# A change to a kernel

A Trainium2 kernel in Tile. Each change is traced through the code before it is run; then its result is given, and at the end why.

## The inputs

From the reference program:

~~~python
D_MODEL = 1024
BATCH = 1
SEQ = 2048
DEPTH = 1
HEAD_DIM = 64
N_HEADS = D_MODEL // HEAD_DIM
N_SB_HEADS = N_HEADS // 2
N_CA_HEADS = N_HEADS - N_SB_HEADS
D_SB = N_SB_HEADS * HEAD_DIM
D_CA = N_CA_HEADS * HEAD_DIM
D_IN = 3 * D_SB + 3 * D_CA
D_FF = 4 * D_MODEL
CHUNK = 64
LEFT_CHUNKS = 8
BAND = (LEFT_CHUNKS + 1) * CHUNK
REL_CLIP = 128
N_REL = 2 * REL_CLIP + 1
Q_BLOCK = 128
EPS = 1e-6
NEG_INF = -1e30
kernel_name = "hybrid_stickbreak_chunkrel_adaln_encoder"
_drawn_inputs = setup_inputs
def setup_inputs(seed: int = 0) -> dict:
    key = jax.random.key(seed)
    ks = jax.random.split(key, 16)
    f32 = jnp.float32
    x = jax.random.normal(ks[0], (BATCH, SEQ, D_MODEL), f32)
    c = jax.random.normal(ks[1], (BATCH, D_MODEL), f32)
    g_norm1 = 1.0 + 0.01 * jax.random.normal(ks[2], (DEPTH, D_MODEL), f32)
    w_in = jax.random.normal(ks[3], (DEPTH, D_MODEL, D_IN), f32) * D_MODEL ** -0.5
    g_q = 1.0 + 0.01 * jax.random.normal(ks[4], (DEPTH, HEAD_DIM), f32)
    g_k = 1.0 + 0.01 * jax.random.normal(ks[5], (DEPTH, HEAD_DIM), f32)
    rel_bias = 0.1 * jax.random.normal(ks[6], (DEPTH, N_CA_HEADS, N_REL), f32)
    w_o = jax.random.normal(ks[7], (DEPTH, D_MODEL, D_MODEL), f32) * D_MODEL ** -0.5
    g_norm2 = 1.0 + 0.01 * jax.random.normal(ks[8], (DEPTH, D_MODEL), f32)
    w1 = jax.random.normal(ks[9], (DEPTH, D_MODEL, D_FF), f32) * D_MODEL ** -0.5
    w2 = jax.random.normal(ks[10], (DEPTH, D_FF, D_MODEL), f32) * D_FF ** -0.5
    w_ada = jax.random.normal(ks[11], (DEPTH, D_MODEL, 6 * D_MODEL), f32) * (0.5 * D_MODEL ** -0.5)
    b_ada = 0.01 * jax.random.normal(ks[12], (DEPTH, 6 * D_MODEL), f32)
    return {"x": x, "c": c, "g_norm1": g_norm1, "w_in": w_in, "g_q": g_q, "g_k": g_k,
            "rel_bias": rel_bias, "w_o": w_o, "g_norm2": g_norm2, "w1": w1, "w2": w2,
            "w_ada": w_ada, "b_ada": b_ada}
def setup_inputs(seed=0):
    import zlib
    import numpy as np
    out = dict(_drawn_inputs(seed))
    spreads = {}
    factors = {'g_norm1': 8.0, 'g_q': 8.0, 'g_k': 8.0, 'rel_bias': 8.0, 'g_norm2': 8.0, 'b_ada': 3.443}
    for name, (base, spread) in spreads.items():
        noise = np.random.default_rng([zlib.crc32(name.encode()), seed]).standard_normal(out[name].shape)
        drawn = base * np.exp(spread * noise) if base else spread * noise
        out[name] = __import__('jax').numpy.asarray(drawn.astype(out[name].dtype))
    for name, factor in factors.items():
        out[name] = (out[name] * factor).astype(out[name].dtype)
    return out
~~~

## The kernel

This version passes the check below. Parts that the changes do not touch are left out, as marked.

~~~python
from contextlib import ExitStack
from itertools import product
import concourse.bass as bass
import concourse.tile as tile
from concourse import mybir
from concourse.masks import make_identity
from concourse._compat import with_exitstack
F32 = mybir.dt.float32
F32R = mybir.dt.float32r
BF16 = mybir.dt.bfloat16
AF = mybir.ActivationFunctionType
ALU = mybir.AluOpType
# ... lines 13 to 24 left out
CW = 256
# ... lines 26 to 33 left out
class Banks:
    def __init__(self, *homes):
        self.homes = list(homes)
    def tile(self, shape, dtype, tag, name):
        pl, tag, bufs = self.homes.pop(0)
        self.homes.append((pl, tag, bufs))
        return pl.tile(shape, dtype, tag=tag, name=name, bufs=bufs)
class Later:
    def __init__(self):
        self.jobs = []
    def add(self, ticks, job):
        self.jobs.append([ticks, job])
# ... lines 46 to 52 left out
    def flush(self):
        while self.jobs:
            self.jobs.pop(0)[1]()
@with_exitstack
def encoder_kernel(ctx, tc, xs, c, g1, g2, w_in, w_first, w_rest, gqk, bias, w_o, w1, w2, w_ada, b_ada, out):
# ... lines 58 to 68 left out
    ring = ctx.enter_context(tc.tile_pool(name="ring", bufs=3))
    padr = ctx.enter_context(tc.tile_pool(name="padr", bufs=1, side="right"))
    padr.tile([P, 56], F32, tag="pad", name="padr")
    pz = ctx.enter_context(tc.tile_pool(name="pz", bufs=4, space=PSUM))
    zb, db = (pz, "z", 4), (pz, "ps", 2)
    dense = Banks(db)
    hx = ctx.enter_context(ExitStack())
    hxp = hx.enter_context(tc.tile_pool(name="hxp", bufs=KT))
    def scratch(name, shape, *counts):
        return {i: dram.tile(shape, F32, name=name + "_".join(map(str, i))) for i in product(*map(range, counts))}
# ... lines 79 to 105 left out
    def column(tag):
        small[tag].append(small[tag].pop(0))
# ... lines 108 to 168 left out
    def mm3(ps, st_hi, st_lo, mv_hi, mv_lo, first, last, more=False):
        pe.matmul(ps, st_hi, mv_hi, start=first, stop=False, skip_group_check=more)
# ... lines 171 to 181 left out
    def residual(g, n, ps, xr):
        dve.scalar_tensor_tensor(xr, ps, mod[:, 2 * KT + n : 2 * KT + n + 1], xr, op0=ALU.mult, op1=ALU.add)
        stores.append(lambda: sp.dma_start(scr_x[g, n], xr))
# ... lines 185 to 191 left out
    if True:
# ... lines 193 to 195 left out
        np_ = pa.enter_context(tc.tile_pool(name="np_", bufs=2))
# ... lines 197 to 220 left out
                raws[key, 0] = ring.tile([P, KT, CW], F32, tag="r8", name=f"wr{key[0]}_{p}")
                src = w_in[p]
            else:
                raws[key, m] = ring.tile([P, KT // 2, TB], F32, tag="r8", name=f"wr{key[0]}_{p}_{m}")
# ... lines 225 to 231 left out
        def weight_parts(key, m):
            f, p = key
            w = w_tile(f"{f}_{p}_{m}")
            wts.setdefault(key, []).append(w)
# ... lines 236 to 251 left out
        def pump():
            while coming and free[0]:
                weight_parts(*coming.pop(0))
        scales = []
        def scale_last():
            for x in scales:
                x[0] += 1
            while scales and scales[0][0] == 2:
                scales.pop(0)[1]()
        def stage(nm):
            return stp.tile([P, 2, TB], F32R, tag="st", name=f"st{nm}")
        def project(key, tb, ht, last):
# ... lines 264 to 284 left out
            for tt in range(4):
# ... lines 286 to 318 left out
                def scale(tt=tt, ps=ps, y=y):
                    q = stp.tile([P, TB], F32, tag="qh", name=f"qh{nm}_{tt}", bufs=6)
                    qh.append(q)
# ... lines 322 to 325 left out
                scales.append([0, scale])
# ... lines 327 to 335 left out
        def prepare_wo(n):
            raw = stp.tile([P, KT, P], F32, tag="bg", name=f"wo{n}", bufs=2)
            sp.dma_start(raw, w_o[n])
            def rest():
# ... lines 340 to 343 left out
            behind.add(4, rest)
        def prepare_bias(h):
            b = stp.tile([P, WIN], F32, tag="bg", name=f"b{h}", bufs=2)
            sp.dma_start(b, bias[h])
            def rest():
# ... lines 349 to 351 left out
            behind.add(4, rest)
# ... lines 353 to 359 left out
        def load_raws(*q):
            while loads and len(raws) - sum(len(wts.get(k, ())) >= (4 if k[1] < 4 else 4 * m + 4) for k, m in raws) < 3:
                load_raw(*loads.pop(0), *q)
# ... lines 363 to 371 left out
        def start_norm(tb, wait, more):
# ... lines 373 to 381 left out
            norms.add(wait, second)
# ... lines 383 to 393 left out
                return [hxp.tile([P, 2, TB], F32R, tag="hx", name=f"ht{tb}_{k}") for k in range(KT)]
# ... lines 395 to 409 left out
        first = (2, 0, 1)
        wraw, adas = [], {}
        def load_first(k):
            if k % 2 == 0:
                wraw.append(ring.tile([P, 2, 3, CW], F32, tag="r8", name=f"wf{k}"))
# ... lines 415 to 474 left out
        pss = [b.tile([P, TB], F32, tag="ps", name=f"pq{p}_3_{n}") for b, (p, n) in zip((pp, pp, pq) * 2, product(first, range(2)))]
# ... lines 476 to 486 left out
        for k in range(KT):
# ... lines 488 to 492 left out
            rest = norm_apply(0, xts[3][k], k, hts[3], np_, "a3") if k else None
            for j in ((KT + k + 1, k + 1) if k else (1,)) if k + 1 < KT else ():
                ada_column(j, adas[j])
                if rest:
                    rest = rest()
            if rest:
                rest()
# ... lines 500 to 508 left out
            if k == KT - 3:
                load_raw(*loads.pop(0), osp)
# ... lines 511 to 514 left out
            for m, p in enumerate(first):
# ... lines 516 to 523 left out
            for m, p in enumerate(first) if k < 2 else ():
# ... lines 525 to 530 left out
        for m, p in enumerate(first):
# ... lines 532 to 535 left out
        for i in range(NH):
            todo.insert(6 * i + 2, (1.8, lambda i=i: prepare_bias(i)))
            todo.insert(6 * i + 5, (4.4, lambda i=i: prepare_wo(i)))
# ... lines 539 to 563 left out
            if (job, n) == ((1, 6, 1), 3):
                end_norm(0, hts[0], KT // 2, KT)
            if (job, n) == ((1, 6, 0), 1):
                sp.dma_start(scr_h, whole[0].bitcast(F32))
        def run_job(n):
            nonlocal credit
            key, t = jobs[n][:2], jobs[n][2]
            last = n + 1 == len(jobs) or jobs[n + 1][:2] != key
            load_raws()
            if last and key != keys[-1]:
                after = keys[keys.index(key) + 1]
                coming.extend((after, m) for m in range(len(wts.get(after, ())), count[after]))
            bank = project(key, t, hts[t], last)
            for b in range(2 if key[1] < 4 else 4):
                hook(jobs[n], b)
                next(bank)
                behind.tick()
                norms.tick()
                later.tick()
                credit += (2.4 if key[0] else 1.65) if key[1] > 3 else 1.0 * key[0]
                while todo and credit > 0:
                    cost, job = todo.pop(0)
                    job()
                    credit -= cost
            for _ in bank:
                pass
            assert not coming
        for n in range(len(jobs) - 1):
            run_job(n)
        for _, job in todo:
            job()
        todo.clear()
        behind.flush()
        affine(1)
    er.close()
    ph = ctx.enter_context(ExitStack())
    if True:
        kp0 = ph.enter_context(tc.tile_pool(name="kp0", bufs=3, side="right"))
        zp = ph.enter_context(tc.tile_pool(name="zp", bufs=6, side="right"))
        zw = ph.enter_context(tc.tile_pool(name="zw", bufs=12, side="right"))
        ppo = ctx.enter_context(tc.tile_pool(name="ppo", bufs=2, space=PSUM))
        ab = (ppo, "acc", 2)
        ldq = osp
        sp = nc.sync
        def load_q(ca, h, g):
            q = kp0.tile([P, 2, TB], F32R, tag="q", name=f"q{ca}_{h}_{g}")
            r = (h % 2) * HD
            for dup in range(2):
                ldq.dma_start(q[dup * HD : (dup + 1) * HD, :, :].bitcast(F32), scr_q[ca, g, h // 2][r : r + HD])
            return q
        def load_k(ca, h, tb, n, nm):
            k = (kp1 if ca else kp0).tile([P, n * TB], F32R, tag=f"k{ca}", name=f"k{ca}_{h}_{nm}")
            r = (h % 2) * HD
            for i in range(n):
                for l in range(2):
                    ldq.dma_start(
                        k[l * HD : (l + 1) * HD, i * TB : (i + 1) * TB].bitcast(F32),
                        scr_k[ca, tb + i, h // 2][l, r : r + HD],
                    )
            return k
        def load_v(ca, h, tb, n, nm):
            v = (kp1 if ca else kp0).tile([P, n * TB // P, 2 * HD], F32R, tag=f"v{ca}", name=f"v{ca}_{h}_{nm}", bufs=3 if ca == 0 else 2)
            for i in range(n):
                ldq.dma_start(
                    v[:, i * 4 : i * 4 + 4].bitcast(F32),
                    scr_v[ca, tb + i, h // 4][h % 4],
                )
            return v
        def finish(u):
            r = (u.h % 2) * HD
            q = HD - r
            if u.h % 2 == 0:
                pend["o", u.g] = op.tile([P, TB], F32, tag="o", name=f"o{u.nm}")
            o = pend["o", u.g]
            tmp = op.tile([P, TB], F32, tag="otmp", name=f"otmp{u.nm}")
            rows = slice(r, r + HD)
            act.copy(tmp[rows, :], u.acc[q : q + HD, :])
            def rest():
                act.copy(o[rows, :], u.acc[rows, :])
                soon.append(add)
# ... lines 644 to 651 stand in the diff
            os = fp.tile([P, 2, TB], F32R, tag="st", name=f"os{u.nm}")
            split(os[:, 0, :], os[:, 1, :], o, pool)
            q = act if u is units[-1] else pool if u.ca and u.g == 0 else sp
            q.dma_start(scr_m[u.g, u.ca * 4 + u.h // 2], os.bitcast(F32))
            if u.ca and u.h == NH - 1 and u.g > 0:
                filler.append(Filler(outproj, u.g))
        pend = {}
        class Unit:
            def __init__(self, h, g, first, last):
                self.h, self.g, self.first, self.last = h, g, first, last
                self.nm = f"{self.ca}_{h}_{g}"
                self.ws = []
                self.wt = {}
            def transposes(self, j):
                kb, q0, q1 = self.blocks[j]
                nm = f"{self.nm}_{kb}"
                wt = pz.tile([P, TB], F32, tag="z", name=f"wt{nm}")
                for qi in range(q0, q1):
                    pe.transpose(wt[:, qi * P : (qi + 1) * P], self.weights(qi, kb), ident)
                self.wt[j] = wt
            def parts(self, j):
                kb, q0, q1 = self.blocks[j]
                nm = f"{self.nm}_{kb}"
                wt = self.wt[j]
                wh = wtp.tile([P, TB], F32R, tag="wth", name=f"wth{nm}")
                wl = wtp.tile([P, TB], F32R, tag="wtl", name=f"wtl{nm}")
                cols = slice(q0 * P, q1 * P)
                split(wh[:, cols], wl[:, cols], wt[:, cols])
                self.wt[j] = (wh, wl, cols, kb)
            def values(self, j):
                if j == 0 and self.first:
                    pend["acc"] = ppo.tile([P, TB], F32, tag="acc", name=f"acc{self.nm}")
                self.acc = pend["acc"]
                wh, wl, cols, kb = self.wt.pop(j)
                end = self.last and j == len(self.blocks) - 1
# ... lines 687 to 693 stand in the diff
                self.c = c
                super().__init__(h, g, c == g, c == NTB - 1)
                self.nm += f"_{c}"
                self.diag = c == g
                self.weight = 0.7 if self.diag else 1.0
                self.blocks = [(kb, 0, kb + 1 if self.diag else 4) for kb in (3, 2, 1, 0)]
            def load(self):
                if self.first:
                    pend["q"] = load_q(0, self.h, self.g)
                    pend["last"] = [None] * 4
                self.q = pend["q"]
                self.carry = pend["last"]
                self.k = self.shared("k", lambda: load_k(0, self.h, self.c, 1, f"{self.g}_{self.c}"))
            def load_values(self):
                self.v = self.shared("v", lambda: load_v(0, self.h, self.c, 1, f"{self.g}_{self.c}"))
            def shared(self, what, get):
                if self.g < 3:
                    pend[what] = get()
                return pend[what]
            def scores(self, qi):
                nm = f"{self.nm}_{qi}"
                c0 = qi * P if self.diag else 0
                n = TB - c0
                self.z = z = pz.tile([P, TB], F32, tag="z", name=f"z{nm}")
                qs = slice(qi * P, (qi + 1) * P)
                pe.matmul(z[:, :n], self.q[:, 0, qs], self.k[:, c0:], start=True, stop=False)
                pe.matmul(z[:, :n], self.q[:, 1, qs], self.k[:, c0:], start=False, stop=True)
            def soft1(self, qi):
                nm = f"{self.nm}_{qi}"
                c0 = qi * P if self.diag else 0
                n = TB - c0
                z = self.z
                w = zw.tile([P, TB], F32, tag="w", name=f"b{nm}")
                pt = zp.tile([P, TB + 1], F32, tag="p", name=f"p{nm}")
                act.activation(z[:, :n], z[:, :n], AF.Sigmoid, scale=-0.125)
                before = ones[:, 0:1] if self.diag else self.carry[qi]
                pool.tensor_copy(pt[:, 0:1], before)
                op, begin = (ALU.max, masked[:, :n]) if self.diag else (ALU.add, zero.to_broadcast([P, n]))
                dve.tensor_tensor_scan(
                    pt[:, 1 : n + 1], z[:, :n], begin, 1.0 if self.diag else before, op0=ALU.mult, op1=op,
                )
                pool.tensor_tensor(w[:, :n], pt[:, :n], pt[:, 1 : n + 1], op=ALU.subtract)
                self.carry[qi] = pt[:, n : n + 1]
                self.ws.append((w, c0))
            def soft2(self, qi):
                pass
            def weights(self, qi, kb):
                w, c0 = self.ws[qi]
                return w[:, kb * P - c0 : (kb + 1) * P - c0]
        class CA(Unit):
            ca = 1
            def __init__(self, h, g):
                super().__init__(h, g, True, True)
                self.weight = 0.9 * (1 if g < NTB - 1 else 0.75)
                self.nk = min(2 * TB, S - g * TB)
                self.tails = {}
                order = [3] + [kb for kb in (4, 2, 1, 0, 5, 6, 7) if kb < self.nk // P]
                self.blocks = [(kb, max(0, kb - 4), min(4, kb + 1)) for kb in order]
            def load(self):
                h, g, nk = self.h, self.g, self.nk
                self.q = load_q(1, h, g)
                if g == 3:
                    k, self.bt = pend["ca"]
                    self.k = k[:, TB:]
                    return
                self.k = load_k(1, h, g, nk // TB, f"{g}")
                self.bt = op.tile([P, WIN], F32, tag="bias", name=f"bias{h}_{g}", bufs=2)
                n = min(WIN, nk)
                sp.dma_start(self.bt[:, :n], scr_b[h,][:, :n])
                pend["ca"] = self.k, self.bt
            def load_values(self):
                if self.g == 3:
                    self.v = pend["cav"][:, TB // P :]
                    return
                self.v = pend["cav"] = load_v(1, self.h, self.g, self.nk // TB, f"{self.g}")
            def size(self, qi):
                n = min(WIN, self.nk - qi * P)
                return n, NEAR if n > TB else n
            def scores(self, qi):
                nm = f"{self.nm}_{qi}"
# ... lines 774 to 785 left out
            def tail(self, qi):
# ... lines 787 to 790 left out
                if n > hn:
                    m = column("m0")
                    t = self.tails.pop(qi)
                    dve.tensor_tensor_reduce(s[:, hn:n], t, self.bt[:, hn:n], -1.0, 3e38, ALU.add, ALU.min, m)
                self.sm[qi] = (s, m)
            def soft1(self, qi):
# ... lines 797 to 801 left out
                self.s, m = self.sm.pop(qi)
# ... lines 803 to 808 left out
            def soft2(self, qi):
# ... lines 810 to 815 left out
                self.ws.append(e)
# ... lines 817 to 819 left out
                first.append(scale)
            def weights(self, qi, kb):
                return self.ws[qi][:, (kb - qi) * P : (kb - qi + 1) * P]
        RESTS = {"wait": 1, "start": 0}
# ... lines 824 to 826 left out
        class Filler:
# ... lines 828 to 831 left out
            def fetch(self, n):
                while len(self.tiles) < n:
                    pl = (hx2, hxp, hxp)[turn[0] % 3]
                    turn[0] += 1
                    for k in range(len(self.tiles), len(self.tiles) + KT // 2):
                        t = pl.tile([P, 2, TB], F32R, tag="hx", name=f"fx{turn[0]}_{k}")
                        sp.dma_start(t.bitcast(F32), self.src(k))
                        self.tiles.append(t)
# ... lines 840 to 843 left out
            def load(self):
                if self.loaders:
                    self.ws.append(self.loaders.pop(0)())
            def first(self):
                while self.loaders:
# ... lines 849 to 854 left out
        def fill_qkv(self, tb, ht, pieces):
# ... lines 856 to 858 left out
                w = ring.tile([P, KT // 2, 2, CW], F32R, tag="r8", name=f"fw{tb}_{piece}_{i}")
# ... lines 860 to 863 left out
                    w = ring.tile([P, 2, 2, TB], F32R, tag="r8", name=f"fw{tb}_{piece}_{k}")
                else:
                    pl = (hx2, hxp, hxp)[turn[0] % 3]
                    w = pl.tile([P, 1, 2, TB], F32R, tag="hx", name=f"fv{tb}_{piece}_{k}")
# ... lines 868 to 879 left out
            for n, piece in enumerate(pieces[1:], 1):
# ... lines 881 to 887 left out
                for t, job in zip(times, loads(piece)):
                    plan.setdefault(t, []).append((n, job))
# ... lines 890 to 892 left out
            for got in self.first():
                parts[0].update(got)
            yield "wait" if tb == 0 else "start"
            for at, (n, j) in enumerate(banks):
# ... lines 897 to 901 left out
                for k in range(KT):
                    for m, job in plan.pop((at, k), ()):
# ... lines 904 to 913 left out
                def keep(piece=piece, j=j, ps=ps, nm=nm, last=last):
                    if piece not in wide:
                        st = fp.tile([P, 2, TB], F32R, tag="st", name=f"st{nm}")
                        act.copy(st[:, 0, :], ps)
                        halves = [(st[:, 0, :], st[:, 1, :], ps)]
                    else:
                        if j % 2 == 0:
                            svs[:] = [
                                fp.tile([P, NH // 2, 2, 2, HD], F32R, tag="st", name=f"sv{nm}_{hf}") for hf in range(2)
                            ]
                        halves = [
                            (
                                sv[:, :, j % 2, 0, :], sv[:, :, j % 2, 1, :],
                                ps[:, hf * CW : (hf + 1) * CW].rearrange("p (h d) -> p h d", d=HD),
                            )
                            for hf, sv in enumerate(svs)
                        ]
                        for hi, lo, half in halves:
                            act.copy(hi, half)
                    parts = list(svs)
                    def rest():
                        for hi, lo, half in halves:
                            dve.tensor_tensor(lo, half, hi.bitcast(F32), op=ALU.subtract)
                        if piece not in wide:
                            at = (0, tb, piece % 2 * 2 + j)
                            to = scr_k[at].rearrange("l d t -> d l t") if piece // 2 else scr_q[at]
                            sp.dma_start(to, st.bitcast(F32))
                        elif j % 2:
                            for hf, sv in enumerate(parts):
                                sp.dma_start(
                                    scr_v[piece // 6, tb, hf][:, :, j - 1 : j + 1, :].rearrange("h p t e -> p h (t e)"),
                                    sv.rearrange("p h t l d -> p h (t l d)").bitcast(F32),
                                )
                        if last:
                            have.add((piece, tb))
                    soon.append(rest)
                keep.bank = True
                yield keep
        def outproj(self, g):
            def load(n):
                w = ring.tile([P, 2, KT, P], F32R, tag="r8", name=f"ow{g}_{n}")
# ... lines 955 to 959 left out
            ws = self.first()
            rx = load_residual(g, 0, xrp)
            yield "wait"
            for n in range(KT):
                w, xr = ws.pop(0), rx
                if g == 1:
                    resident[n] = w
                if n + 2 < KT:
                    ws.append(load(n + 2))
# ... lines 969 to 980 left out
        def finish_row(g, n, ps, xr):
            residual(g, n, ps, xr)
            if g < 2 and drain:
                return
            stores.pop()()
            if g < 2:
                return
            def square():
                sq = rows[g] if n == 0 else op.tile([P, TB], F32, tag="otmp", name=f"sq{g}_{n}")
                act.activation(sq, xr, AF.Square)
                if n:
                    soon.append(lambda: add(sq))
            def add(sq):
                pool.tensor_tensor(rows[g], rows[g], sq, op=ALU.add)
                if n == KT - 1:
                    later.add(14 if g == 3 else 3, second)
            def second():
                pv = norm_columns(dense, rows[g], f"m{g}")
                def powers():
                    y = norm_powers(op, pv, f"m{g}")
                    later.add(2, lambda: spread(y))
                later.add(1, powers)
            def spread(y):
                dg = op.tile([P, TB], F32, tag="otmp", name=f"ndgm{g}").rearrange("p (a b) -> p a b", b=P)
                def part(i):
                    dve.tensor_tensor(
                        dg[:, i : i + 2], ident.unsqueeze(1).to_broadcast([P, 2, P]),
                        y[:, i : i + 2].unsqueeze(2).to_broadcast([P, 2, P]), op=ALU.mult,
                    )
                part(0)
                later.add(1, lambda: part(2))
                later.add(3, lambda: third(dg))
            def third(dg):
                pr = dense.tile([P, TB], F32, tag="ps", name=f"prm{g}")
                for i in range(4):
                    pe.matmul(pr[:, i * P : (i + 1) * P], ones, dg[:, i, :], start=True, stop=True)
                later.add(1, lambda: dve.tensor_copy(rows[g], pr))
            if n == 0:
                rows[g] = rp.tile([P, TB], F32, tag="r", name=f"r{g}")
            soon.append(square)
        LAG = 8
        STEPS = 4
        AVLAG = 3
        CAP = 5
        units = []
        for gs in ((2, 3), (1,), (0,)):
            units += [SB(h, g, c) for h in range(NH) for g in gs for c in range(g, NTB)]
            units += [CA(h, g) for h in range(NH) for g in gs]
        have = set()
        def step_shares(units, work):
            def pace(n):
                return 0.109 if n <= 2 * 128 - 20 else n * 0.000417 + 0.0135
            def vec(n):
                return n * 0.00105 + 0.08
            def scores(u, qi):
                if not u.ca:
                    n = TB - (qi * P if u.diag else 0)
                    return 2 * pace(n), n * 0.00227 + 0.1
                n, hn = u.size(qi)
                tail = n - hn
                return 2 * pace(hn) + (4 * pace(tail) if tail and qi < 2 else 0), n * 0.0013 + 0.5
            own, vector = [], []
            total = STEPS * len(units)
            for i in range(total + LAG):
                t = v = 0.0
                if i + 1 < total:
                    t += scores(units[(i + 1) // STEPS], (i + 1) % STEPS)[0]
                if i < total:
                    v += scores(units[i // STEPS], i % STEPS)[1]
                if i >= LAG:
                    u, st = units[(i - LAG) // STEPS], (i - LAG) % STEPS
                    nb = len(u.blocks)
                    for kb, q0, q1 in u.blocks[nb * st // STEPS : nb * (st + 1) // STEPS]:
                        t += (q1 - q0) * 0.109 + 2 * pace((q1 - q0) * P)
                        v += vec((q1 - q0) * P)
                own.append(t)
                vector.append(v)
            scale = (work * 0.227 + sum(own)) / sum(vector)
            return [max(0.15, scale * v - t) for v, t in zip(vector, own)]
        filler = [Filler(fill_qkv, 1, hts[1], (2, 3, 10, 0, 1)), Filler(fill_qkv, 0, None, (2, 3, 4, 10, 0, 1))]
        work = 14 * 48.0 + 5 * KT * KT * 3 / 2
        shares = step_shares(units, work)
# ... lines 1063 to 1069 stand in the diff
            weight -= part
            rest = max(0, rest - 1)
            while credit >= 1 and filler and not rest:
                got = next(filler[0].gen, None)
                if got is None:
                    filler.pop(0)
                elif got == "ahead":
                    for f in filler[1:2]:
                        f.ahead()
                elif callable(got):
                    soon.append(got)
                    rest = 1
                elif got in RESTS:
                    rest = RESTS[got]
                else:
                    credit -= got
                    work -= got
        def force(f):
            got = next(f.gen, None)
            if callable(got):
                got()
            return None if got is None else callable(got)
        def load(u):
# ... lines 1093 to 1100 stand in the diff
            u.values(j)
        VST = 2
        AHEAD = 2
        for u in units[:AHEAD]:
            load(u)
        for _ in range(2):
            filler[0].load()
        run_job(len(jobs) - 1)
        units[0].scores(0)
        later.flush()
        pa.close()
        hx2 = hx.enter_context(tc.tile_pool(name="hx2", bufs=KT // 2))
        xrp = hx.enter_context(tc.tile_pool(name="xrp", bufs=3))
        kp1 = ph.enter_context(tc.tile_pool(name="kp1", bufs=3, side="right"))
        op = ph.enter_context(tc.tile_pool(name="op", bufs=2))
        pado = ph.enter_context(tc.tile_pool(name="pado", bufs=1))
        pado.tile([P, 80], F32, tag="pad", name="pado")
        fp = ph.enter_context(tc.tile_pool(name="fp", bufs=4))
        wtp = ph.enter_context(tc.tile_pool(name="wtp", bufs=4))
        dgp = ph.enter_context(tc.tile_pool(name="dgp", bufs=1))
        masked = dgp.tile([P, TB], F32, name="masked")
        pool.memset(masked, 1.0)
        pool.affine_select(
            out=masked, in_=masked, pattern=[[-1, TB]], base=0, channel_multiplier=1, compare_op=ALU.is_ge, fill=0.0,
        )
        ldq = sp
        steps = [(u, st) for u in units for st in range(STEPS)]
        turns = {STEPS * n: 4 if u.ca else 8 for n, u in enumerate(units) if n and u.ca != units[n - 1].ca}
        for i in range(len(steps) + LAG):
            if i % STEPS == 0:
                if i // STEPS + AHEAD < len(units):
                    load(units[i // STEPS + AHEAD])
            vi = i - VST
            if vi >= 0 and vi % STEPS == 0 and vi // STEPS < len(units):
                units[vi // STEPS].load_values()
            front, fs = steps[i] if i < len(steps) else (None, 0)
            back, bs = steps[i - LAG] if i >= LAG else (None, 0)
            done = list(soon)
            soon.clear()
            js = []
            if back is not None:
                nb = len(back.blocks)
                js = range(nb * bs // STEPS, nb * (bs + 1) // STEPS)
            for j in js:
                back.transposes(j)
            if front is not None:
                front.soft1(fs)
            while first:
                first.pop(0)()
            for j in js:
                back.parts(j)
                late.append((back, j))
            if front is not None:
                front.soft2(fs)
            for job in done:
                if hasattr(job, "bank"):
                    heavy.append(job)
# ... lines 1158 to 1165 stand in the diff
                u, st = steps[i + 1]
                u.scores(st)
            fill(shares[i], turns.get(i, 0))
# ... lines 1169 to 1176 stand in the diff
    ph.close()
    NP = DFF // P // 2
    HK = KT // 2
    PLAIN = (1, 6)
    DOUBLE = (7, 2, 5, 3, 4)
    OUTER = (1, 5, 6, 3, 7, 2, 4)
    OUTER_NAME = {1: "11", 2: "12", 4: "22"}
    HOME = {1: 1, 2: 1, 5: 5, 3: 5, 6: 6, 7: 6, 4: 6}
    HP = NP // 2
    CN = TB // 2
    scr_t = {(i, pr): dram.tile([P, HP, CN], F32, name=f"scr_t{i}_{pr}") for i in DOUBLE for pr in (3, 5, 6, 7)}
    scr_hid = scratch("scr_hid", [P, 2, TB], 2, 8, NP // 2)
    scr_s = scratch("scr_s", [P, 2, TB], 7, NP // 2)
    pm = ctx.enter_context(ExitStack())
    if True:
        opp = pm.enter_context(tc.tile_pool(name="opp", bufs=8, side="right"))
        tp = pm.enter_context(tc.tile_pool(name="tp", bufs=7, side="right"))
        spare = pm.enter_context(tc.tile_pool(name="spare", bufs=1, side="right"))
        accp = pm.enter_context(tc.tile_pool(name="accp", bufs=12, side="right"))
        hop = {k: pm.enter_context(tc.tile_pool(name=f"hop{k}", bufs=1, side="right")) for k in range(2)}
        np2 = pm.enter_context(tc.tile_pool(name="np2", bufs=2, side="right"))
        pp = Banks(zb, zb, ab, db, zb, zb, ab, db)
        fresh, seeded = Banks(zb, zb, db), Banks(ab)
        def operand(src, nm, eng=None, dst=None):
            o = opp.tile([P, 2, TB], F32R, tag="op", name=f"op{nm}") if dst is None else dst
            split(o[:, 0, :], o[:, 1, :], src, eng)
            return o
        homes = [ring, ring, spare, ring]
        def raw_pair(shape, dtype, name):
            homes.append(homes.pop(0))
            return homes[-1].tile(shape, dtype, tag="r8", name=name)
        def column_sum(eng, out, a, b, op):
            eng.tensor_tensor(out, a, b, op=op)
            return out
        def temp(nm):
            return tp.tile([P, TB], F32, tag="t", name=f"t{nm}")
        def kept(nm):
            return accp.tile([P, TB], F32, tag="c", name=f"c{nm}")
        def bank(nm, banks=pp):
            return banks.tile([P, TB], F32, tag="ps", name=f"ps{nm}")
        steps, jobs = [], {}
        def at(n, job):
            jobs.setdefault(n, []).append(job)
        hops = {}
        def norm2(tb, step):
            acc = rp.tile([P, TB], F32, tag="r", name=f"r{tb}")
            xs = {}
            def load(k):
                xs[k] = temp(f"xn{tb}_{k}")
                sp.dma_start(xs[k], scr_x[tb, k])
            def add(k):
                x = xs.pop(k)
                act.activation(x if k else acc, x, AF.Square)
                if k:
                    dve.tensor_tensor(acc, acc, x, op=ALU.add)
            def second():
                dg = norm_rstd(padl, fresh, acc, f"m{tb}", None, np2.tile([P, TB], F32, tag="ndg", name=f"ndgm{tb}", bufs=1))
                def third():
                    pr = bank(f"r{tb}", fresh)
                    for i in range(4):
                        pe.matmul(pr[:, i * P : (i + 1) * P], ones, dg[:, i, :], start=True, stop=True)
                    dve.tensor_copy(acc, pr)
                    rows[tb] = acc
                later.add(6, third)
            for k in range(KT):
                at(step + 3 * k, lambda k=k: load(k))
                at(step + 3 * k + 4, lambda k=k: add(k))
            at(step + 3 * KT + 4, lambda: later.add(3, second))
        def right_blocks(mb, k, home):
            y = {}
            tiles = [(nm, 2 * mb + tb, k + HK * kk) for nm, tb, kk in (("11", 1, 0), ("12", 0, 0), ("21", 1, 1), ("22", 0, 1))]
            def load():
                for nm, tb, kk in tiles:
                    y[nm] = home(f"y{mb}_{k}_{nm}")
                    sp.dma_start(y[nm], scr_x[tb, kk])
            def high(i, nm):
                hops[i, k] = hop[k].tile([P, 2, TB], F32R, tag=f"h{i}_{k}", name=f"h{mb}_{i}_{k}")
                act.copy(hops[i, k][:, 0, :], y[nm])
            def low(i, nm):
                dve.tensor_tensor(hops[i, k][:, 1, :], y[nm], hops[i, k][:, 0, :].bitcast(F32), op=ALU.subtract)
# ... lines 1257 to 1282 left out
            def rest():
# ... lines 1284 to 1299 left out
            return load, scale, mixed, rest, multiply, shift, begin, lambda: next(steps_of)
# ... lines 1301 to 1308 left out
        class First(Step):
# ... lines 1310 to 1314 left out
            def ready(self):
                return OUTER_NAME.get(self.i, self.i) in First.pair.get((self.mb, self.j), ())
            def prepare(self, home=None):
# ... lines 1318 to 1320 left out
                self.w = operand(d[OUTER_NAME.get(i, i)], f"w{self.nm}", dst=home)
# ... lines 1322 to 1343 left out
            def run(self):
# ... lines 1345 to 1366 left out
                if i == 2:
                    c11 = self.hidden(kept(f"y{nm}"), 1, ps)
                    def rest():
                        c12, c22 = d["c12"], d["c22"]
                        t1 = column_sum(dve, kept(f"a{nm}"), c12, c11, ALU.subtract)
                        self.keep(5, t1)
                        d["t2"] = column_sum(dve, kept(f"b{nm}"), c22, t1, ALU.subtract)
                        self.keep(6, d["t2"])
                        self.keep(7, column_sum(dve, c12, c22, c12, ALU.subtract))
                    later.add(3, rest)
                if i == 4:
                    c21 = self.hidden(kept(f"z{nm}"), 2, ps)
                    def end():
                        self.keep(4, column_sum(dve, kept(f"e{nm}"), c21, d["t2"], ALU.subtract))
                        del First.pair[self.mb, self.j]
                    later.add(3, end)
            def hidden(self, c, i=None, src=None):
                if src is not None:
                    act.activation(c, src, AF.Relu)
                def square():
# ... lines 1387 to 1389 left out
                    if i:
                        later.add(2, lambda: self.keep(i, c))
                later.add(2, square)
                return c
            def keep(self, i, src):
                dst = scr_hid[self.mb, i, self.j // 2][:, self.j % 2, :]
                o = First.others.pop((self.mb, self.j, i), None)
                if o is None:
                    sp.dma_start(dst, src)
                    return
                column_sum(dve, o, src, o, ALU.subtract)
                later.add(2, lambda: sp.dma_start(dst, o))
# ... lines 1402 to 1404 left out
        def second_sums(j, step):
            t = []
            def load():
                t.append(raw_pair([P, 2, 2, TB], F32, f"w2s_{j}"))
# ... lines 1409 to 1492 left out
        def outer_sums(i, m, step):
            t = []
            def load():
                t.append(raw_pair([P, 2, 2, TB], F32, f"wt{i}_{m}"))
# ... lines 1497 to 1513 left out
        def narrow_sums(i, k, step):
            t = []
            r, s = {2: (0, 1), 4: (1, 1)}[i]
            def load():
                for a in range(2):
                    t.append(temp(f"wn{i}_{k}_{a}"))
# ... lines 1520 to 1529 left out
        class Outer(Step):
# ... lines 1531 to 1573 left out
            def end(self, n):
# ... lines 1575 to 1578 left out
                for b, done in {5: (("22", 0),), 6: (("12", 0),), 3: (("12", 1),), 7: (("22", 1),), 2: (("11", 1),), 4: (("21", 1),)}.get(pr, ()):
# ... lines 1580 to 1584 left out
            def load_x(self, b):
                home = kept if self.i in (5, 7) and b in ("22", "11") else temp
                for n in range(2):
                    Outer.outs[b, n] = []
                    for r, odd in {2: ((0, 1),), 3: ((0, 0),), 4: ((1, 1),), 7: ((1, 1), (1, 0)), 5: ((0, 0), (1, 0))}[self.i]:
# ... lines 1590 to 1592 left out
                        Outer.outs[b, n].append((x, mb, row, odd, self.i in (2, 3, 4) or (self.i == 5 and r > 0)))
# ... lines 1594 to 1620 left out
        class Mixed(Step):
# ... lines 1622 to 1630 left out
            def load(self):
                g, n = self.g, self.n
                self.w = resident.pop(n, None)
                if self.w is None:
                    self.w = ring.tile([P, 2, KT, P], F32R, tag="r8", name=f"wo{g}_{n}")
# ... lines 1636 to 1640 left out
            def run(self):
# ... lines 1642 to 1649 left out
                later.add(2, stores.pop())
# ... lines 1651 to 1656 left out
        for mb in (1, 0):
# ... lines 1658 to 1679 left out
            if mb:
# ... lines 1681 to 1691 left out
                rest = len(steps)
                lent = lambda nm: rp.tile([P, TB], F32, tag="r", name=nm)
                for n in range(HK):
                    update(1, n, rest + 4 + 12 * n, lent, True)
# ... lines 1696 to 1698 left out
        def plain_loads(f, leads):
            for m in range(0, NP, 2):
                at(f + m - (leads.pop(0) if leads else 7), steps[f + m].load)
# ... lines 1702 to 1724 left out
        left = filler.pop(0)
        def row():
            while force(left) is False:
                pass
            while len(stores) > 2:
                stores.pop(0)()
# ... lines 1731 to 1742 left out
        while row() is not None:
            pass
        while stores:
            stores.pop(0)()
# ... lines 1747 to 1759 left out
        for n, s in enumerate(steps):
            while nxt is not None and ready - used + nxt.tiles <= 8 and nxt.ready():
# ... lines 1762 to 1767 left out
            for job in jobs.get(n, ()):
                job()
            if n == KT - 1:
                firsts = spare.tile([P, 2, 2, TB], F32R, tag="r8", name="opr")
# ... lines 1772 to 1816 left out
~~~

## The check

Each version is built for the chip and then run in the instruction-level simulator with its race detector on. The run must end, and the outputs must be finite and agree with the reference within bounds. A version can fail by a data race, a semaphore race, a deadlock, NaN or inf, wrong values, a read of memory that it has not written, or a refusal by the build. The simulator fills memory that was never written with NaN and refuses most reads of bytes that still belong to an earlier tile. Tile gives a tile its slot at its first write; tiles of one tag take their slots in the order in which the code first writes them, while other ready work may be reordered; a deadlock over slots is found when the kernel is built.

## Change 1, to the kernel above

~~~diff
--- before.py
+++ after.py
@@ -644,8 +644,8 @@
             def add():
                 pool.tensor_tensor(o[rows, :], o[rows, :], tmp[rows, :], op=ALU.add)
                 if u.h % 2:
-                    wait({3: 6, 0: 2}.get(u.g, 4) - 1, lambda: heavy.append(lambda: keep(u, o)))
-            heavy.append(rest)
+                    wait({3: 5, 0: 2}.get(u.g, 3), lambda: (urgent if u.g > 1 else heavy).append(lambda: keep(u, o)))
+            urgent.append(rest)
         def wait(steps, job):
             soon.append(job if steps == 1 else lambda: wait(steps - 1, job))
         def keep(u, o):
@@ -687,7 +687,7 @@
                 pe.matmul(self.acc[:, cols], self.v[:, kb, :], wh[:, cols], start=self.first and j == 0, stop=False)
                 pe.matmul(self.acc[:, cols], self.v[:, kb, :], wl[:, cols], start=False, stop=end)
                 if end:
-                    soon.append(lambda: heavy.append(lambda: finish(self)))
+                    soon.append(lambda: urgent.append(lambda: finish(self)))
         class SB(Unit):
             ca = 0
             def __init__(self, h, g, c):
@@ -1063,7 +1063,7 @@
         weight = sum(shares)
         credit = 0.0
         rest = 0
-        late, soon, first, heavy = [], [], [], []
+        late, soon, first, heavy, urgent = [], [], [], [], []
         def fill(part, more=0):
             nonlocal credit, rest, work, weight
             credit = min(credit, CAP) + part * (work - credit) / (weight * 0.95) + more
@@ -1093,8 +1093,8 @@
             need = (10,) if u.ca else (2, 3, 0, 1) + ((4,) if u.g == 0 else ())
             if u.g < 2:
                 while not all((p, u.g) in have for p in need):
-                    while soon or heavy:
-                        (heavy or soon).pop(0)()
+                    while soon or heavy or urgent:
+                        (urgent or heavy or soon).pop(0)()
                     force(filler[0])
             u.load()
         def value(u, j):
@@ -1158,8 +1158,9 @@
                 else:
                     job()
             short = front is not None and not front.ca and front.diag and fs > 1
-            for _ in range(max(0, len(heavy) - 3) if short else min(len(heavy), 1 + (len(heavy) > 3))):
-                heavy.pop(0)()
+            n = len(urgent) + len(heavy)
+            for _ in range(max(0, n - 3) if short else min(n, 1 + (n > 3))):
+                (urgent or heavy).pop(0)()
             while len(late) > AVLAG:
                 value(*late.pop(0))
             if i + 1 < len(steps):
@@ -1169,8 +1170,8 @@
             later.tick()
         for u, j in late:
             value(u, j)
-        while soon or heavy:
-            (heavy or soon).pop(0)()
+        while soon or heavy or urgent:
+            (urgent or heavy or soon).pop(0)()
         later.flush()
     sp = osp
     drain.append(True)
~~~

### Trace

1. The diff in order.
 - Hunk 1: the delay before `keep` goes from `{3: 6, 0: 2}.get(u.g, 4) - 1` (g=3: 5, g=0: 1, else 3) to `{3: 5, 0: 2}.get(u.g, 3)` (5, 2, 3). `keep` goes to `urgent` for g>1 and otherwise stays on `heavy`. `rest` goes to `urgent`. Tags touched through order: `o`, `otmp`, `st`, and the bank `acc`.
 - Hunk 2: `finish` is queued on `urgent`.
 - Hunk 3: the list `urgent` is created.
 - Hunk 4: the drain in `load(u)` empties `urgent` too.
 - Hunk 5: the per-step budget counts both lists and pops `urgent` first; a name `n` is assigned in the kernel's body.
 - Hunk 6: the final drain includes `urgent`.
 No shape, index, pool or operand changes.

2. Names. Is `urgent` bound before a closure uses it? `finish` and `values` run only through `value(...)` inside the step loop, after `late, soon, first, heavy, urgent = [], [], [], [], []`. `urgent.append(rest)` sits in `finish`, whose own `def rest()` shadows the integer `rest` of `fill`, so the function is what gets queued. The new `n` is a plain local of the kernel: `run_job(n)`, `finish_row(g, n, ...)` and `Filler.fetch(self, n)` take it as a parameter, the comprehension for `turns` has its own, and later loops assign it before use. A closure in the left-out lines that reads the outer `n` late cannot be excluded, but none is printed.

3. Are jobs lost or duplicated? Popping: `for _ in range(max(0, n - 3) if short else min(n, 1 + (n > 3)))`. With urgent=1, heavy=0: one pop. If that pop is `finish`, it appends `rest`, left for a later step. With urgent=1, heavy=3: n=4, two pops: `finish`, then the `rest` just appended, ahead of the banks. The count never exceeds the initial n, so `(urgent or heavy).pop(0)` never meets two empty lists. In `load`, `(urgent or heavy or soon).pop(0)()` runs while any is non-empty; each job appends finitely many others, so it ends. The last drain empties all three before `ph.close()`.

4. Order inside one unit pair. Can `keep` read `o` before both halves are added? `rest` writes `o[rows]` and queues `add` on `soon`; `add` of the odd head queues `wait(...)`. The even head's `finish` enters `urgent` before the odd one's (a CA unit is 4 steps, and with gs=(2,3) the same g recurs every 8). `urgent` is FIFO, so the even `rest` comes first, its `add` enters `soon` first, and the odd `add` alone launches `keep`. In `load`'s drain the even chain is likewise ahead. `pool.tensor_tensor(o[rows, :], ..., tmp[rows, :])` of each half therefore precedes `split(os..., o, pool)`. No unwritten byte is read.

5. Slots of `o` (2 buffers), with steps counted. CA in gs=(2,3), odd h, g=3: last value at T, `finish` popped about T+1, `rest` T+1 or T+2, `add` at T+2 or T+3, and five steps later, T+8 at the latest in the uncrowded case, `keep`. The next even head's last value for g=3 comes at T+8, and its `rest` near T+10. Old `keep` precedes new `o` in code, and in a crowded step FIFO of `urgent` holds that order. For g=2 the delay is 3, so earlier. For g=1 CA pairs come every 8 steps with delay 3 and only one g live, so two slots leave a spare even with `keep` on `heavy`. For g=0 the delay grows to 2, the period is still 8 steps. The change brings the releases of `o` and `acc` forward for the busy phases.

6. `acc` (2 banks). A new tile is taken at `if j == 0 and self.first`. Old readers are `act.copy(tmp[rows, :], u.acc[q : q + HD, :])` and `act.copy(o[rows, :], u.acc[rows, :])`. Both are now popped first, so each bank is read sooner in code than before. TensorE write against ScalarE read on one bank raises a collision, as the Trainium skill's PSUM page says; here the next occupant is a new tile of the same slot, whose first write depends on the release after those reads. No unordered access.

7. Starved banks: does delaying `keep` of `fill_qkv` close a cycle? Banks use `ps` with 2 buffers, and a third bank's matmuls may now stand in code before the first bank's `act.copy`. That matmul waits for the copy and for the `dve` subtract in its `rest`; the copy needs its own matmuls, an `st` slot and its place behind the `act` calls written earlier. `st` (4 buffers) is taken in code order, so an `os` from an urgent `keep` may precede it. `os` needs `o`, which needs `acc`, `otmp` and matmuls of `values`. `otmp` in this phase holds only `tmp`, released by `add`.

8. `st` held across two banks. `svs[:] = [...]` takes two slots at even j, and they are freed by the DMA in `rest` after odd j. With `os` tiles between: sv0, sv1, os, os fill four, and CA (g=2, g=3) can yield two close together. A fifth tile waits for an `os` store or for the odd bank, whose copy writes slots already held and takes no new one. Its matmuls need a `ps` slot freed by an earlier bank in FIFO order. No cycle here either.

9. The dangerous shape would be `dg`, tag `otmp`, which is released only by `third`'s `dense` tile: `ps` waiting on a bank copy, that copy on `st`, that on `otmp`, that on `dg`, that on a later `ps`. `dg` arises only from `finish_row` with g≥2, in `outproj`, which stands in `filler` behind both `fill_qkv` entries. The evacuation shown for it, `residual(g, n, ps, xr)`, takes no `st` slot, and its `xr` was loaded earlier. The chain breaks there. Lines 969 to 980, which queue it, are left out.

10. DRAM order. `outproj` reads what `keep` stored to `scr_m`. It is appended by `keep` of CA head NH-1. All keeps of one g have one delay and one list, each FIFO, so none of that g is still waiting in code. g=2's keep comes before g=3's (earlier and shorter delay), so `filler` order is unchanged and `left = filler.pop(0)` meets the outproj of g=1 as before. `have.add` still follows the store in `rest`, and `load(u)` drains before checking again; the k, q, v reads stay behind the writes in code.

11. Weighing. No new operand, engine or size appears; only code order moves, and each tile's dependencies still run from earlier writes. The riskiest place is the later evacuation of `ps` banks behind `urgent`, which `min(n, 1 + (n > 3))` keeps draining outside `short` steps. What remains is slot order with the left-out lines. The forecast is a pass, with a build-time slot deadlock as the main alternative.

Verdict before the run: it passes the check (chance of passing: 86 in 100).

### Result

The version passed the check.

## Why change 1 passed

A near version deadlocked:

~~~text
DeadlockException: Deadlock detected!
Tile o1_0_3_6877 (needed by I-6909, InstTensorCopy from kernel.py::33) is waiting for a slot of tag 'o' of pool 'op' (bufs=2); all of that tag's slots are held by o0_6_3_3_6291, o1_0_2_6751.
Tile wt1_1_3_1_6974 (needed by I-6975, InstMatmult from kernel.py::33) is waiting for a slot of tag 'z' of pool 'pz' (bufs=4); all of that tag's slots are held by cz1_2_3_1_6946, cz1_2_3_2_6968, wt1_1_3_2_6952, wt1_1_3_3_6923.
Tile q1_4_2_7022 (needed by I-7023, InstDMACopy from kernel.py::612) is waiting for a slot of tag 'q' of pool 'kp0' (bufs=3); all of that tag's slots are held by q1_2_3_6661, q1_3_2_6768, q1_3_3_6920.
[cut]
~~~

From that version to this one (the hunks that bear on the fault; 3 others are left out):

~~~diff
--- before.py
+++ after.py
@@ -645,6 +645,6 @@
                 pool.tensor_tensor(o[rows, :], o[rows, :], tmp[rows, :], op=ALU.add)
                 if u.h % 2:
-                    wait({3: 6, 0: 2}.get(u.g, 4), lambda: heavy.append(lambda: keep(u, o)))
-            heavy.insert(0, rest)
+                    wait({3: 5, 0: 2}.get(u.g, 3), lambda: (urgent if u.g > 1 else heavy).append(lambda: keep(u, o)))
+            urgent.append(rest)
         def wait(steps, job):
             soon.append(job if steps == 1 else lambda: wait(steps - 1, job))
@@ -688,5 +688,5 @@
                 pe.matmul(self.acc[:, cols], self.v[:, kb, :], wl[:, cols], start=False, stop=end)
                 if end:
-                    soon.append(lambda: heavy.insert(0, lambda: finish(self)))
+                    soon.append(lambda: urgent.append(lambda: finish(self)))
         class SB(Unit):
             ca = 0
@@ -1159,6 +1159,7 @@
                     job()
             short = front is not None and not front.ca and front.diag and fs > 1
-            for _ in range(max(0, len(heavy) - 3) if short else min(len(heavy), 1 + (len(heavy) > 3))):
-                heavy.pop(0)()
+            n = len(urgent) + len(heavy)
+            for _ in range(max(0, n - 3) if short else min(n, 1 + (n > 3))):
+                (urgent or heavy).pop(0)()
             while len(late) > AVLAG:
                 value(*late.pop(0))
~~~

Tag `o` has two buffers. With `for gs in ((2, 3), (1,), (0,))` the g=2 and g=3 sums are both live, so the next g=3 tile must reuse the previous pair's slot. The previous `keep` must therefore be written before the next even head's `act.copy(o[rows, :], ...)`. Tiles of one tag are first written in code order; other ready work may be reordered, but here `Ordered` passes every `act` call through `keep_in_program_order`, so a `keep` written after that `act.copy` cannot go ahead of it; that a late `keep` leaves the slot held is what the near version's message shows.

With T the last `values` of `SB(7, 3, 3)`, that of `CA(0, 3)` falls 8 steps later. Here `finish` runs at T+1, `add` at T+2 or T+3, `keep` enters `urgent` at T+7 or T+8, and the next `finish` enters at T+9. `(urgent or heavy).pop(0)` is FIFO, so `keep` goes first and no bank stands ahead of it.

The near version waited 6, so `keep` arrived at T+8 or T+9 at the back of `heavy`, behind any banks, while `heavy.insert(0, ...)` put the next `finish` and `rest` in front. Its message fits: `o1_0_3_6877` waits while `o0_6_3_3_6291` and `o1_0_2_6751` hold both slots. The `z` and `q` waits are likely consequences; the message is cut. The kernel before the change also waited 5 for g=3 and appended every job to one FIFO, `heavy`, so no later job could overtake a `keep` already queued.

On a chip. No chip run of this version is shown, and a pass in the simulator leaves that open.

The trace in hindsight. Step 5 decided it: it names the two `o` buffers, the 8-step spacing, `keep` by T+8 and the next `rest` near T+10, and FIFO for crowded steps. Recounted, these agree; the pair in the near message is SB to CA rather than CA to CA, with the same spacing of 8. One sentence of step 2 is false: `finish` and `values` do not run only inside the step loop, since `for u, j in late: value(u, j)` and the last drain run them after it; `urgent` is bound before either, so the conclusion stands. Step 11 ranked the `ps` banks as riskiest, while the near run shows the `o` slots to be the tighter place. Steps 7 and 8 argued about `st` and `ps` partly by guess, and steps 2, 9 and 10 leaned on left-out lines or an unshown state of `filler`; the pass settles these for the build and simulator only.

To carry over. When deferred jobs get a priority queue, check for each tile tag that the job releasing a slot is still written before the job that first writes the tag's next tile, counting the delay against the spacing of reuse.
